# A change to a kernel

A Trainium2 kernel in Tile. Each change is traced through the code before it is run; then its result is given, and at the end why.

## The inputs

From the reference program:

~~~python
D_MODEL = 1024
BATCH = 1
SEQ = 256
DEPTH = 2
GRID_W = 64
CTX_LEN = 256
EPS = 1e-6
ROPE_BASE = 10000.0
Q_BLOCK = 128
MLA_HEADS = 8
MLA_Q_RANK = 256
MLA_KV_RANK = 256
MLA_NOPE = 64
MLA_ROPE = 32
MLA_V = 64
MLA_SCALE = (MLA_NOPE + MLA_ROPE) ** -0.5
DIFF_HEADS = 4
DIFF_DH = 64
SWA_HEADS = 8
SWA_KV_HEADS = 2
SWA_DH = 64
WINDOW = 128
SWA_BLOCK = WINDOW
D_FF = -(-8 * D_MODEL // (3 * 256)) * 256
N_BRANCH = 3
BRANCH_A = MLA_HEADS * MLA_V
BRANCH_B = DIFF_HEADS * 2 * DIFF_DH
BRANCH_C = SWA_HEADS * SWA_DH
KV_SPLITS = (MLA_KV_RANK, MLA_ROPE, 2 * DIFF_HEADS * DIFF_DH, DIFF_HEADS * 2 * DIFF_DH,
             SWA_KV_HEADS * SWA_DH, SWA_KV_HEADS * SWA_DH)
Q_SPLITS = (MLA_Q_RANK, 2 * DIFF_HEADS * DIFF_DH, SWA_HEADS * SWA_DH, N_BRANCH * D_MODEL)
KV_WIDTH = sum(KV_SPLITS)
IN_WIDTH = KV_WIDTH + sum(Q_SPLITS)
kernel_name = 'hybrid_mla_diff_swa_prefix_dit'
_drawn_inputs = setup_inputs
def setup_inputs(seed: int = 0) -> dict:
    key = jax.random.key(seed)
    ks = iter(jax.random.split(key, 32))
    L, D = DEPTH, D_MODEL
    def nrm(shape, std=1.0):
        return jax.random.normal(next(ks), shape, jnp.float32) * std
    def w(shape, fan_in, gain=1.0):
        return nrm(shape, gain * fan_in ** -0.5)
    def gain_vec(shape):
        return 1.0 + nrm(shape, 0.05)
    return {
        'x': nrm((BATCH, SEQ, D)),
        'c': nrm((BATCH, D)),
        'ctx': nrm((BATCH, CTX_LEN, D)),
        'c_ctx': nrm((D,)),
        'w_ada': w((L, D, 6 * D), D, 0.5),
        'b_ada': nrm((L, 6 * D), 0.05),
        'attn_pre_norm': gain_vec((L, D)),
        'attn_post_norm': gain_vec((L, D)),
        'ffn_pre_norm': gain_vec((L, D)),
        'ffn_post_norm': gain_vec((L, D)),
        'w_in': w((L, D, IN_WIDTH), D),
        'mla_q_norm': gain_vec((L, MLA_Q_RANK)),
        'w_uq': w((L, MLA_Q_RANK, MLA_HEADS * (MLA_NOPE + MLA_ROPE)), MLA_Q_RANK),
        'mla_kv_norm': gain_vec((L, MLA_KV_RANK)),
        'w_ukv': w((L, MLA_KV_RANK, MLA_HEADS * (MLA_NOPE + MLA_V)), MLA_KV_RANK),
        'diff_lambda': nrm((L, 4, DIFF_DH), 0.1),
        'diff_norm': gain_vec((L, 2 * DIFF_DH)),
        'swa_sink': nrm((L, SWA_HEADS), 0.5),
        'w_branch_a': w((L, BRANCH_A, D), BRANCH_A),
        'w_branch_b': w((L, BRANCH_B, D), BRANCH_B),
        'w_branch_c': w((L, BRANCH_C, D), BRANCH_C),
        'w_o': w((L, D, D), D),
        'w_gate_up': w((L, D, 2 * D_FF), D),
        'w_down': w((L, D_FF, D), D_FF),
    }
def setup_inputs(seed=0):
    import zlib
    import numpy as np
    out = dict(_drawn_inputs(seed))
    spreads = {}
    factors = {'ffn_post_norm': 2.788,
     'mla_q_norm': 8.0,
     'mla_kv_norm': 7.331,
     'diff_lambda': 6.965,
     'swa_sink': 200.0,
     'diff_norm': 8.0,
     'w_branch_c': 3.836}
    for name, (base, spread) in spreads.items():
        noise = np.random.default_rng([zlib.crc32(name.encode()), seed]).standard_normal(out[name].shape)
        drawn = base * np.exp(spread * noise) if base else spread * noise
        out[name] = jnp.asarray(drawn.astype(out[name].dtype))
    for name, factor in factors.items():
        out[name] = (out[name] * factor).astype(out[name].dtype)
    return out
~~~

## The kernel

This version passes the check below. Parts that the changes do not touch are left out, as marked.

~~~python
import math
from contextlib import ExitStack
import numpy as np
import concourse.bass as bass
import concourse.tile as tile
from concourse import mybir
from concourse._compat import with_exitstack
F32 = mybir.dt.float32
F32R = mybir.dt.float32r
BF16 = mybir.dt.bfloat16
AF = mybir.ActivationFunctionType
ALU = mybir.AluOpType
AX = mybir.AxisListType
PSUM = bass.MemoryType.PSUM
DRAM = bass.MemoryType.DRAM
P = 128
D = 1024
KD = D // P
NTOK = 256
DEPTH = 2
EPS = 1e-6
GRID_W = 64
ROPE_BASE = 10000.0
MLA_SCALE = 96.0 ** -0.5
DFF = 2816
NF = DFF // P
MASKED = -1.0e30
O_CKV, O_KR, O_DK, O_DV, O_SK, O_SV = 0, 256, 288, 800, 1312, 1440
O_CQ, O_DQ, O_SQ, O_G = 1568, 1824, 2336, 2848
CA = 128 + 2
CB = 256 * 5
def _angles(axis_dim):
    r = np.repeat(np.arange(NTOK // GRID_W, dtype=np.float32), GRID_W)
    col = np.tile(np.arange(GRID_W, dtype=np.float32), NTOK // GRID_W)
    e = -np.arange(0, axis_dim, 2, dtype=np.float32) / np.float32(axis_dim)
    inv = np.power(np.float64(ROPE_BASE), e.astype(np.float64)).astype(np.float32)
    return r[None, :] * inv[:, None], col[None, :] * inv[:, None]
def _rope_tables(d):
    ang = _angles(d // 2)
    n = d // 4
    c, s = [], []
    for a in ang:
        cs, sn = np.cos(a.astype(np.float64)), np.sin(a.astype(np.float64))
        c += [cs, cs]
        s += [-sn, sn]
    return np.concatenate(c).astype(np.float32), np.concatenate(s).astype(np.float32)
def _constants():
# ... lines 48 to 54 left out
    b[:, 0:256] = np.tile(c64, (2, 1))
    b[:, 256:512] = np.tile(s64, (2, 1))
# ... lines 57 to 64 left out
    def __init__(self, blocks, compute, tag=""):
        self.blocks, self.compute, self.tag = blocks, compute, tag
@with_exitstack
def trunk(ctx: ExitStack, tc: tile.TileContext, x, c, cx, c_ctx, w_ada, b_ada, attn_pre, attn_post,
# ... lines 69 to 71 left out
    cp = ctx.enter_context(tc.tile_pool(name="cp", bufs=1))
    wp = ctx.enter_context(tc.tile_pool(name="wp", bufs=2))
    bp = ctx.enter_context(tc.tile_pool(name="bp", bufs=1))
    sp = ctx.enter_context(tc.tile_pool(name="sp", bufs=2))
    pp = ctx.enter_context(tc.tile_pool(name="pp", bufs=1, space=PSUM))
    dp = ctx.enter_context(tc.tile_pool(name="dp", bufs=1, space=DRAM))
    ctx.enter_context(tc.manual_schedule())
    BANKS = {"g": 4, "S": 2, "T": 1, "V": 1}
    def bank(tag="g"):
        return pp.tile([P, 512], F32, tag=tag, bufs=BANKS[tag], name=f"ps{tag}")
    def s8(shape, dt, name):
        return bp.tile(shape, dt, tag="s8", bufs=11, name=name)
    def small(shape, name, bufs=3, dt=F32):
        return sp.tile(shape, dt, tag=name, bufs=bufs, name=name)
    def work():
        return sp.tile([P, 512], F32, tag="w2", bufs=7, name="work")
    ca = cp.tile([P, CA], F32, name="ca")
    nc.sync.dma_start(ca, const_a)
    ident, sel_f = ca[:, 0:128], ca[:, 128:130]
    vr = cp.tile([64, P], F32, name="vr")
    nc.vector.memset(vr, 0.0)
    VC, VAP, VFP, VQ, VKV, VDN = 0, 16, 32, 48, 52, 56
    nc.sync.dma_start(vr[VC:VC + 8], c.rearrange("o (t p) -> (o t) p", p=P))
    nc.sync.dma_start(vr[VC + 8:VC + 16], c_ctx.rearrange("(t p) -> t p", p=P))
    nc.gpsimd.dma_start(vr[VAP:VAP + 16], attn_pre.rearrange("l (t p) -> (l t) p", p=P))
    nc.gpsimd.dma_start(vr[VFP:VFP + 16], ffn_pre.rearrange("l (t p) -> (l t) p", p=P))
    nc.gpsimd.dma_start(vr[VQ:VQ + 4], q_norm.rearrange("l (t p) -> (l t) p", p=P))
    nc.gpsimd.dma_start(vr[VKV:VKV + 4], kv_norm.rearrange("l (t p) -> (l t) p", p=P))
    nc.gpsimd.dma_start(vr[VDN:VDN + 2], diff_norm)
    br = cp.tile([96, P], F32, name="br")
    nc.gpsimd.dma_start(br, b_ada.rearrange("l (t p) -> (l t) p", p=P))
    mhalf = cp.tile([P, 4], F32, name="mhalf")
    nc.gpsimd.memset(mhalf, -0.5)
    ones = cp.tile([P, P], F32, name="ones")
    nc.gpsimd.memset(ones, 1.0)
    def split_into(hi, lo, src, scale=None):
        if scale is None:
            nc.scalar.copy(hi, src)
            nc.vector.tensor_tensor(lo, src, hi.bitcast(F32), ALU.subtract)
        else:
            nc.scalar.activation(hi, src, AF.Copy, scale=scale)
            nc.vector.scalar_tensor_tensor(lo, src, scale, hi.bitcast(F32), ALU.mult, ALU.subtract)
    NHL, NRAW = 3, 3
    units, flat, state = [], [], {"load": 0, "split": 0, "next": 0}
    def W(src, k, n, scale=None, keep=False, pieces=None):
        return {"src": pieces or [src], "k": k, "n": n, "scale": scale, "keep": keep}
    def add(blocks, compute, tag=""):
        u = Unit(blocks, compute, tag)
        units.append(u)
        for b in blocks:
            b["unit"] = u
            flat.append(b)
    def do_load(b):
        r = wp.tile([P, 1024], F32, tag="raw", bufs=NRAW, name="raw")
        b["raw"] = r[:, :b["k"] * b["n"]].rearrange("p (k n) -> p k n", k=b["k"])
        off = 0
        for s in b["src"]:
            n = s.shape[-1]
            nc.sync.dma_start(b["raw"][:, :, off:off + n], s.rearrange("(k p) n -> p k n", p=P))
            off += n
    def do_split(b):
        k, n = b["k"], b["n"]
        if b["keep"]:
            hl = s8([P, 2, 1024], F32R, "kept")
        else:
            hl = wp.tile([P, 2, 1024], F32R, tag="hl", bufs=NHL, name="hl")
        b["parts"] = [hl[:, i, :k * n].rearrange("p (k n) -> p k n", k=k) for i in range(2)]
        split_into(b["parts"][0], b["parts"][1], b.pop("raw"), b["scale"])
# ... lines 140 to 158 left out
    def run_unit():
        u = units[state["next"]]
        state["next"] += 1
        idx = flat.index(u.blocks[0]) if u.blocks else None
        if u.blocks:
            ahead(idx + len(u.blocks), sum(not b["keep"] for b in u.blocks), 2)
        yield from u.compute(*[b["parts"] for b in u.blocks])
    fill = {"D": None, "n": 0.0, "acc": 0.0}
    def fillers(cost):
        if fill["D"] is None:
            return
        fill["acc"] += cost * fill["n"]
        while fill["acc"] > 0:
            v = next(fill["D"], None)
            if v is None:
                fill["D"] = None
                return
            fill["acc"] -= v
    def flush():
        if fill["D"] is not None:
            for _ in fill["D"]:
                pass
        fill.update(D=None, acc=0.0)
    def start_fill(gen, rate):
        flush()
        fill.update(D=gen, n=rate, acc=0.0)
    def drive(n, side=None, ratio=1.0):
        acc = 0.0
        for _ in range(n):
            for cost in run_unit():
                fillers(cost)
                acc += cost * ratio
                while side is not None and acc > 0:
                    v = next(side, None)
                    if v is None:
                        side = None
                    else:
                        acc -= v
        if side is not None:
            for _ in side:
                pass
    def mm3(ps, a, b, asl, bsl, ks, first=True, last=True):
        for i, k in enumerate(ks):
            st, en = first and i == 0, last and i == len(ks) - 1
            nc.tensor.matmul(ps, lhsT=asl(a[0], k), rhs=bsl(b[0], k), start=st, stop=False)
            nc.tensor.matmul(ps, lhsT=asl(a[0], k), rhs=bsl(b[1], k), start=False, stop=False)
            nc.tensor.matmul(ps, lhsT=asl(a[1], k), rhs=bsl(b[0], k), start=False, stop=en)
            n = 1
            for s in ps.shape[1:]:
                n *= s
            yield 3 * n / 2400
    def now(gen):
        for _ in gen:
            pass
    def full(w, k):
        return w[:, k, :]
    def tok(t):
        return lambda w, k: w[:, k, t * P:(t + 1) * P]
    def cols(a, b):
        return lambda w, k: w[:, k, a:b]
    def rsqrt(ss, n, eps_n):
        r = small([P, n], f"rs{n}")
        nc.vector.tensor_scalar(r, ss, eps_n, None, ALU.add)
        o = small([P, n], f"rq{n}")
        nc.gpsimd.tensor_tensor(o, r, mhalf[:, :n], ALU.pow)
        return o
    def sumsq(src, ss):
        j = work().bitcast(BF16)[:, :src.shape[-1]]
        nc.scalar.activation(j, src, AF.Square, accum_out=ss)
    vt = cp.tile([P, 64], F32, name="vt")
    siluc = cp.tile([P, 32, KD], F32, name="siluc")
    nc.gpsimd.memset(siluc, 0.0)
    ps_ = bank("V")
    nc.tensor.transpose(ps_[:, :64], vr, ident[:64, :64])
    nc.vector.tensor_copy(vt, ps_[:, :64])
    nc.scalar.activation(siluc[:, 0:2, :], vt[:, VC:VC + 16].rearrange("p (s t) -> p s t", s=2), AF.Silu)
    bt = cp.tile([P, 96], F32, name="bt")
    ps_ = bank("V")
    nc.tensor.transpose(ps_[:, :96], br, ident[:96, :96])
    nc.vector.tensor_copy(bt, ps_[:, :96])
    mods = {}
    def mod_finish(l, kind, q, m, pv):
        ns = pv.shape[-1]
        o = l * 48 + kind * 8 + 2 * q
        b = bt[:, o:o + 2].rearrange("p (f o) -> p f o", o=1).to_broadcast([P, 2, ns])
        mq = m[:, 2 * q:2 * q + 2, :ns]
        nc.vector.tensor_tensor(mq, pv, b, ALU.add)
        if kind in (1, 4):
            off = (VAP if kind == 1 else VFP) + 8 * l + 2 * q
            w = vt[:, off:off + 2].rearrange("p (f o) -> p f o", o=1).to_broadcast([P, 2, ns])
            nc.vector.scalar_tensor_tensor(mq, mq, 1.0, w, ALU.add, ALU.mult)
            nc.vector.tensor_scalar(mq, mq, 32.0, None, ALU.mult)
    def mod_tile(kind):
        return cp.tile([P, KD, 2], F32, tag=f"mod{kind}", name=f"mod{kind}")
    def ada_dve(l, kind, ns):
        gate = kind in (2, 5)
        m = bp.tile([P, 2, D], F32, tag="gw", bufs=1, name="gw") if gate else mod_tile(kind)
        mods[l, kind] = m
        src = w_ada[l]
        def raw(q, h):
            w = sp.tile([P, 4, 256], F32, tag="xt", bufs=2, name="aw")
            c0 = kind * D + q * 256
            nc.sync.dma_start(w, src[h * 512:(h + 1) * 512, c0:c0 + 256].rearrange("(k p) n -> p k n", p=P))
            return w
        nxt = raw(0, 0)
        for q in range(4):
            acc = sp.tile([P, 2, 256], F32, tag="acc", bufs=1, name="acc")
            if gate:
                bw = sp.tile([P, 2, 256], F32, tag="bw", bufs=1, name="bw")
                post = attn_post if kind == 2 else ffn_post
                c0 = kind * D + q * 256
                nc.gpsimd.dma_start(bw[:, 0], b_ada[l:l + 1, c0:c0 + 256].to_broadcast([P, 256]))
                nc.gpsimd.dma_start(bw[:, 1], post[l:l + 1, q * 256:(q + 1) * 256].to_broadcast([P, 256]))
            for h in range(2):
                w = nxt
                if (q, h) != (3, 1):
                    nxt = raw(q + h, 1 - h)
                for k in range(4):
                    for s in range(ns):
                        sc = siluc[:, s, 4 * h + k:4 * h + k + 1]
                        if h == 0 and k == 0:
                            nc.vector.tensor_scalar(acc[:, s], w[:, k], sc, None, ALU.mult)
                        else:
                            nc.vector.scalar_tensor_tensor(acc[:, s], w[:, k], sc, acc[:, s], ALU.mult, ALU.add)
                    yield 0.34 * ns
            ps = bank("T")
            if gate:
                for s in range(ns):
                    nc.tensor.matmul(ps[:, s * 256:(s + 1) * 256], lhsT=ones, rhs=acc[:, s], start=True, stop=True)
                pv = ps[:, :256 * ns].rearrange("p (s n) -> p s n", s=ns)
                mq = m[:, :ns, q * 256:(q + 1) * 256]
                nc.vector.tensor_tensor(mq, pv, bw[:, 0:1].to_broadcast([P, ns, 256]), ALU.add)
                for s in range(ns):
                    nc.vector.scalar_tensor_tensor(mq[:, s], mq[:, s], 32.0, bw[:, 1], ALU.mult, ALU.mult)
            else:
                for f in range(2):
                    for s in range(ns):
                        nc.tensor.matmul(ps[:, f * ns + s:f * ns + s + 1], lhsT=acc[:, s, f * P:(f + 1) * P],
                                         rhs=ones[:, 0:1], start=True, stop=True)
                mod_finish(l, kind, q, m, ps[:, :2 * ns].rearrange("p (f s) -> p f s", s=ns))
            yield 0.3
    def chain(*gens):
        for g in gens:
            yield from g
    cur = {}
    for t in range(4):
        src = cx if t < 2 else x
        cur[t] = src[0, (t % 2) * P:(t % 2 + 1) * P, :]
    def hT_tiles():
        return [bp.tile([P, KD, 512], F32R, tag="hT", bufs=2, name="hT") for _ in range(2)]
    def load_x(t):
        xt = sp.tile([P, D], F32, tag="xt", bufs=2, name="xt")
        nc.gpsimd.dma_start(xt, cur[t])
        return xt
    def normed(xt):
        ss = small([P, 1], "ssn")
        sumsq(xt, ss)
        r = rsqrt(ss, 1, D * EPS)
        xn = []
        for b in range(2):
            xn.append(work())
            nc.vector.tensor_scalar(xn[b], xt[:, b * 512:(b + 1) * 512], r, None, ALU.mult)
        return xn
    def transposed(xn, tag="T"):
        ps = bank(tag)
        for k in range(4):
            nc.tensor.transpose(ps[:, k * P:(k + 1) * P], xn[:, k * P:(k + 1) * P], ident)
        return ps.rearrange("p (k n) -> p k n", k=4)
    def modulate_T(xn, t, hT, col, ms, mb):
        s = 1 if t < 2 else 0
        for b in range(2):
            pv = transposed(xn[b])
            f = work().rearrange("p (k n) -> p k n", k=4)
            ks = slice(4 * b, 4 * b + 4)
            if b == 0:
                nc.vector.tensor_tensor(f, pv, ms[:, ks, s:s + 1].to_broadcast([P, 4, P]), ALU.mult)
                nc.gpsimd.tensor_tensor(f, f, mb[:, ks, s:s + 1].to_broadcast([P, 4, P]), ALU.add)
            else:
                for k in range(4):
                    nc.scalar.activation(f[:, k, :], pv[:, k, :], AF.Identity,
                                         scale=ms[:, 4 + k, s:s + 1], bias=mb[:, 4 + k, s:s + 1])
            split_into(hT[0][:, ks, col:col + P], hT[1][:, ks, col:col + P], f)
            yield 0.43
    def add_residual(t, ys, ss, gw, xt):
        s = 1 if t < 2 else 0
        for h in range(2):
            if (t, h) not in ss:
                ss[t, h] = small([P, 1], "ssy", bufs=8)
                sumsq(ys[h], ss[t, h])
        sm = small([P, 1], "smy")
        nc.vector.tensor_scalar(sm, ss[t, 0], ss[t, 1], D * EPS, ALU.add, ALU.add)
        r = small([P, 1], "ry")
        nc.gpsimd.tensor_tensor(r, sm, mhalf[:, :1], ALU.pow)
        for h, y in enumerate(ys):
            hs = slice(h * 512, (h + 1) * 512)
            yt = work()
            nc.vector.scalar_tensor_tensor(yt, y, r, gw[:, s, hs], ALU.mult, ALU.mult)
            (nc.gpsimd if h == 0 else nc.vector).tensor_tensor(xt[:, hs], xt[:, hs], yt, ALU.add)
    zT = [s8([P, 4, 512], F32, "zT") for _ in range(2)]
    xts = [load_x(0), load_x(1)]
    aws = {}
    def ada_load(kind, q):
        w = s8([P, 2, 4, 256], F32, "aw")
        for h in range(2):
            nc.sync.dma_start(w[:, h], w_ada[0, h * 512:(h + 1) * 512, kind * D + q * 256:kind * D + (q + 1) * 256]
                              .rearrange("(k p) n -> p k n", p=P))
        aws[kind, q] = w
    for q in range(4):
        for kind in (1, 0):
            ada_load(kind, q)
    cb = cp.tile([P, CB], F32, name="cb")
    nc.gpsimd.dma_start(cb, const_b)
    c64, s64 = cb[:, 0:256], cb[:, 256:512]
    c32, s32 = cb[:, 768:1024], cb[:, 1024:1280]
    identr = cp.tile([P, P], F32R, name="identr")
    nc.vector.tensor_copy(identr, ident)
    maskr = cp.tile([P, 2, P], F32R, name="maskr")
    nc.vector.tensor_copy(maskr, cb[:, 512:768].rearrange("p (a b) -> p a b", a=2))
    sink = cp.tile([P, DEPTH * 8], F32, name="sink")
    nc.gpsimd.dma_start(sink, swa_sink.rearrange("l h -> (l h)").rearrange("(o n) -> o n", o=1).to_broadcast([P, DEPTH * 8]))
    nsink = cp.tile([P, DEPTH * 8], F32, name="nsink")
    nc.vector.tensor_scalar(nsink, sink, -1.0, None, ALU.mult)
    for t in range(4):
        xn = normed(xts[t])
        if t < 2:
            xts.append(load_x(t + 2))
        for b in range(2):
            pv = transposed(xn[b], "g")
            dst = zT[b][:, :, t * P:(t + 1) * P]
            if b:
                nc.scalar.copy(dst, pv)
            else:
                nc.vector.tensor_copy(dst, pv)
    hT = hT_tiles()
    mods[0, 1], mods[0, 0] = mod_tile(1), mod_tile(0)
    for q in range(4):
        for kind in (1, 0):
            w = aws[kind, q]
            ps = bank("S")
            for k in range(KD):
                j = 32 * (k % 4)
                nc.tensor.matmul(ps[j:j + 32, :256], lhsT=siluc[:, :, k], rhs=w[:, k // 4, k % 4, :], start=k < 4, stop=k >= 4)
            asb = work()[:, :256]
            nc.vector.tensor_copy(asb, ps[:, :256])
            ps = bank("V")
            for f in range(2):
                nc.tensor.matmul(ps[:, 2 * f:2 * f + 2], lhsT=asb[:, f * P:(f + 1) * P], rhs=sel_f, start=True, stop=True)
            mod_finish(0, kind, q, mods[0, kind], ps[:, :4].rearrange("p (f s) -> p f s", s=2))
        for k in (2 * q, 2 * q + 1):
            f = work()
            for s in range(2):
                cs = slice(256 * (1 - s), 256 * (2 - s))
                nc.vector.tensor_scalar(f[:, cs], zT[k // 4][:, k % 4, cs], mods[0, 1][:, k, s:s + 1], mods[0, 0][:, k, s:s + 1],
                                        ALU.mult, ALU.add)
            split_into(hT[0][:, k], hT[1][:, k], f)
    SH16 = [i ^ 16 for i in range(32)]
    SH8 = [i ^ 8 for i in range(32)]
    def rope(dst, ps, rows, cos, sin, mask):
        n = ps.shape[-1]
        sh = sp.tile([P, 256], F32, tag="rsh", bufs=2, name="rsh")[rows, :n]
        t1 = sp.tile([P, 256], F32, tag="rt1", bufs=2, name="rt1")[rows, :n]
        nc.vector.stream_shuffle(sh, ps, mask)
        nc.vector.tensor_tensor(t1, ps, cos[rows], ALU.mult)
        nc.gpsimd.tensor_tensor(sh, sh, sin[rows], ALU.mult)
        nc.gpsimd.tensor_tensor(dst, t1, sh, ALU.add)
    def attend(steps):
        n = len(steps)
        for j in range(n + 4):
            if 0 <= j - 4 < n:
                steps[j - 4].get("F", lambda: None)()
            if j < n:
                steps[j]["S"]()
            if 0 <= j - 1 < n:
                steps[j - 1]["E"]()
            yield steps[j]["cost"][0] if j < n else 0.2
            if 0 <= j - 2 < n and "T" in steps[j - 2]:
                steps[j - 2]["T"]()
                yield steps[j - 2]["cost"][1]
            if 0 <= j - 3 < n and "V" in steps[j - 3]:
                steps[j - 3]["V"]()
                yield steps[j - 3]["cost"][2]
    def softmax_exp(st, ps, nk, sm, nm, floor=None):
        nc.vector.tensor_reduce(nm, ps[:, :nk], AX.X, ALU.max, negate=True)
        if floor is not None:
            nc.vector.tensor_scalar(nm, nm, floor, None, ALU.min)
        st["p"] = work()
        nc.scalar.activation(st["p"][:, :nk], ps[:, :nk], AF.Exp, bias=nm, accum_out=sm)
    def p_T(st, nk, act):
        pt = bank("T")
        for k in range(nk // P):
            nc.tensor.transpose(pt[:, k * P:(k + 1) * P], st["p"][:, k * P:(k + 1) * P], ident)
        st["pT"] = work()
        if act:
            nc.scalar.copy(st["pT"][:, :nk], pt[:, :nk])
        else:
            nc.vector.tensor_copy(st["pT"][:, :nk], pt[:, :nk])
    def weigh(st, nk, av, v):
        n = nk // P
        for k in range(n):
            nc.tensor.matmul(av, lhsT=st["pT"][:, k * P:(k + 1) * P], rhs=v(k), start=k == 0, stop=k == n - 1)
    def out_T(o, f, oT, qts, scale=None):
        pt = bank("T")
        for i, t in enumerate(qts):
            nc.tensor.transpose(pt[:, i * P:(i + 1) * P], o[:, t], ident)
        n = P * len(qts)
        split_into(oT[0][:, f, 512 - n:512], oT[1][:, f, 512 - n:512], pt[:, :n], scale)
    L = [{} for _ in range(DEPTH)]
    L[0]["hT"] = hT
    def head64_steps(l, env, bn, qk, v, floor, mask):
        qts, nq = env["qts"], len(env["qts"])
        steps = []
        for h in range(8):
            hs = {}
            for i, t in enumerate(qts):
                nk = 256 if t < 2 else 512
                st = {"cost": (nk * 4 / 2400, nk / P * 0.107, nk / P * 0.107)}
                def S(st=st, h=h, t=t, nk=nk, i=i, hs=hs):
                    if i == 0:
                        hs["sm"], hs["nm"] = small([P, 4], "sm"), small([P, 4], "nm")
                    st["ps"] = bank("S")
                    q, k = qk(h, t, nk)
                    m = mask(t)
                    nc.tensor.matmul(st["ps"][:, :nk], lhsT=q, rhs=k, start=True, stop=m is None)
                    if m is not None:
                        nc.tensor.matmul(st["ps"][:, m[0] * P:(m[0] + 1) * P], lhsT=identr, rhs=maskr[:, m[1], :], start=False, stop=True)
                def E(st=st, h=h, nk=nk, i=i, hs=hs):
                    softmax_exp(st, st["ps"], nk, hs["sm"][:, i:i + 1], hs["nm"][:, i:i + 1], floor and floor(h))
                def T(st=st, nk=nk, i=i):
                    p_T(st, nk, i % 2)
                def V(st=st, h=h, nk=nk, i=i, hs=hs):
                    if i == 0:
                        hs["av"] = bank("V")
                    weigh(st, nk, hs["av"][:, i * 64:(i + 1) * 64], lambda k: v(h, k))
                    if i < nq - 1:
                        return
                    if floor is not None:
                        es = small([P, 4], "es")
                        nc.scalar.activation(es[:, :nq], hs["nm"][:, :nq], AF.Exp, bias=sink[:, l * 8 + h:l * 8 + h + 1])
                        nc.vector.tensor_tensor(hs["sm"][:, :nq], hs["sm"][:, :nq], es[:, :nq], ALU.add)
                    rs = small([P, 4], "rsm")
                    nc.vector.reciprocal(rs[:, :nq], hs["sm"][:, :nq])
                    if h % 2 == 0:
                        env["o", bn] = work().rearrange("p (t e) -> p t e", e=P)
                    nc.vector.tensor_tensor(env["o", bn][:, qts[0]:4, (h % 2) * 64:(h % 2 + 1) * 64],
                                            hs["av"][:, :64 * nq].rearrange("p (t e) -> p t e", e=64),
                                            rs[:, :nq].rearrange("p (t o) -> p t o", o=1).to_broadcast([P, nq, 64]), ALU.mult)
                st.update(S=S, E=E, T=T, V=V)
                if h % 2 and i == nq - 1:
                    st["F"] = lambda h=h: out_T(env["o", bn], h // 2, env["oT", bn], qts)
                steps.append(st)
        return steps
    def diff_steps(l, env):
        qts, nq = env["qts"], len(env["qts"])
        steps = []
# ... lines 513 to 520 left out
                    def S(st=st, h=h, t=t, nk=nk, m=m):
                        rows = slice(64 * m, 64 * m + 64)
                        st["ps"] = bank("S")
                        nc.tensor.matmul(st["ps"][:, :nk], lhsT=env["dqT"][rows, h, t * P:(t + 1) * P], rhs=env["dkT"][rows, h, 0:nk],
                                         start=True, stop=True)
                    def E(st=st, nk=nk, m=m, pair=pair):
                        if m == 0:
                            pair["sm"] = small([P, 2], "sm2")
                        softmax_exp(st, st["ps"], nk, pair["sm"][:, m:m + 1], small([P, 1], "nmd", bufs=4))
                        if m == 0:
                            return
                        rs = small([P, 2], "rsd")
                        nc.vector.reciprocal(rs, pair["sm"])
                        nc.vector.tensor_tensor(rs[:, 1:2], rs[:, 1:2], env["lam"], ALU.mult)
                        p0, p1 = pair[0]["p"], pair[1]["p"]
                        nc.vector.tensor_scalar(p1[:, :nk], p1[:, :nk], rs[:, 1:2], None, ALU.mult)
                        nc.vector.scalar_tensor_tensor(p1[:, :nk], p0[:, :nk], rs[:, 0:1], p1[:, :nk], ALU.mult, ALU.subtract)
                    st.update(S=S, E=E)
                    if m == 1:
                        def T(st=st, nk=nk):
                            p_T(st, nk, 1)
# ... lines 542 to 561 left out
    def mixers(l):
# ... lines 563 to 565 left out
        NQ = 512 - TQ0
        qts = env["qts"] = [2, 3] if last else [0, 1, 2, 3]
        wl = w_in[l]
        def norm_T(ps, n, t, dst, wcol, extra=None):
            ss = small([P, 1], "ssn")
            sumsq(ps[:, :256], ss)
# ... lines 572 to 590 left out
        def kr_out(t, ps):
            dst = env["krT"][64:96, t * P:(t + 1) * P]
            if t < 2:
                nc.scalar.copy(dst, ps)
            else:
                cs = slice((t - 2) * P, (t - 1) * P)
                rope(dst, ps, slice(64, 96), c32[:, cs], s32[:, cs], SH8)
        def two_part(tag):
            t_ = s8([P, 2, 2, 512], F32R, tag)
            return [t_[:, 0], t_[:, 1]]
        CK = ((0, 3), (3, 6), (6, 8))
        def later(gens):
            for g in gens:
                next(g, None)
# ... lines 605 to 623 left out
            def ckv1(*parts):
                env["ckvT"], env["krT"] = two_part("ckvT"), s8([P, 512], F32, "krT")
                for t in range(4):
                    ps = bank()
                    for j, (k0, k1) in enumerate(CK):
                        yield from mm3(ps[:, :288], [a[:, k0:k1] for a in env["hT"]], parts[j], tok(t), full, range(k1 - k0), j == 0, j == 2)
                    env["nt", t] = norm_T(ps, 288, t, env["ckvT"], 2, kr_out)
                    next(env["nt", t])
                    if t:
                        next(env["nt", t - 1])
            add([W(wl[k0 * P:k1 * P, 0:288], k1 - k0, 288) for k0, k1 in CK], ckv1, "ckv")
        def cq(*parts):
            env["cqT"] = two_part("cqT")
            for i, t in enumerate(qts):
                ps = bank()
                for j in range(2):
                    yield from mm3(ps[:, :256], [a[:, 4 * j:4 * j + 4] for a in env["hT"]], parts[j], tok(t), full, range(4), j == 0, j == 1)
                env["nq", t] = norm_T(ps, 256, t, env["cqT"], 0)
                next(env["nq", t])
                next(env["nt", 3] if i == 0 else env["nq", qts[i - 1]])
        add([W(wl[512 * j:512 * j + 512, O_CQ:O_CQ + 256], 4, 256) for j in range(2)], cq, "cq")
        def proj_T(parts, dst, n0, do_scale=None):
            ps = bank()
            n = 512 - n0
            yield from mm3(ps[:, :n], parts, env["hT"], full, cols(n0, 512), range(KD))
            if n0 == 0:
                nc.scalar.copy(dst[:, 0:256], ps[:, 0:256])
            rope(dst[:, 256:512], ps[:, n - 256:n], slice(0, P), c64, s64, SH16)
        def dkq(name, i, n0):
            def f(parts):
                if i == 0:
                    env[name] = s8([P, 4, 512], F32, name)
                yield from proj_T(parts, env[name][:, i, :], n0)
                if name == "dkT" and i == 0:
                    next(env["nq", 3])
            return f
# ... lines 660 to 678 left out
        def uq(g):
            def f(parts):
                qT = env["qT", g] = s8([P, 4, 512], F32, "qT")
                for h in range(4):
                    ps = bank()
                    yield from mm3(ps[:96, :NQ], parts, env["cqT"], cols(h * 96, (h + 1) * 96), cols(TQ0, 512), range(2))
                    if not last:
                        nc.scalar.copy(qT[0:96, h, 0:256], ps[0:96, 0:256])
                    nc.scalar.copy(qT[0:64, h, 256:512], ps[0:64, NQ - 256:NQ])
                    rope(qT[64:96, h, 256:512], ps[64:96, NQ - 256:NQ], slice(64, 96), c32, s32, SH8)
            return f
# ... lines 690 to 694 left out
        def sk(parts):
            env["sx"] = s8([P, 2, 512], F32, "sx")
            yield from proj_T(parts, env["sx"][:, 0], 0)
        def sv(parts):
            ps = bank()
            yield from mm3(ps, parts, env["hT"], full, full, range(KD))
            vT = work()
            nc.scalar.copy(vT, ps)
            env["vT"] = vT
        def sv_T():
            pt = bank()
            for t in range(4):
                nc.tensor.transpose(pt[:, t * P:(t + 1) * P], env["vT"][:, t * P:(t + 1) * P], ident)
            nc.scalar.copy(env["sx"][:, 1], pt)
        add([W(wl[:, O_SK:O_SK + P], KD, P)], sk, "sk")
        add([W(wl[:, O_SV:O_SV + P], KD, P)], sv, "sv")
        def sq(i):
            def f(parts):
                if i == 0:
                    env["sqT"] = s8([P, 4, 512], F32, "sqT")
                yield from proj_T(parts, env["sqT"][:, i, :], TQ0)
                if i == 0:
                    sv_T()
            return f
# ... lines 719 to 722 left out
            def f(parts):
                if j == 0:
                    env["dv"] = s8([P, 4, 512], F32, "dv")
                    env["pv"] = [bank() for _ in range(4)]
                for t in range(4):
                    yield from mm3(env["pv"][t], [a[:, 2 * j:2 * j + 2] for a in env["hT"]], parts, tok(t), full, range(2), j == 0, j == 3)
                    if j == 3:
                        if t % 2:
                            nc.scalar.copy(env["dv"][:, t], env["pv"][t])
                        else:
                            nc.vector.tensor_copy(env["dv"][:, t], env["pv"][t])
# ... lines 734 to 736 left out
        def gate(i):
            def f(parts):
                ps = bank()
                yield from mm3(ps[:, :NQ], parts, env["hT"], full, cols(TQ0, 512), range(KD))
                env["gt", i % 2] = work()[:, :NQ]
                nc.scalar.activation(env["gt", i % 2], ps[:, :NQ], AF.Tanh, scale=0.5)
            return f
# ... lines 744 to 786 left out
        def post(t):
            xt = env["xt"][t]
            add_residual(t, env["y", t], {}, mods[l, 2], xt)
            xd = dp.tile([P, D], F32, name=f"xd{l}_{t}")
# ... lines 791 to 803 left out
        def gu(i, g):
            def f(parts):
                ps = env["gu", g] = bank()
                yield from mm3(ps[:, :NQ], parts, env["hF"], full, cols(0, NQ), range(KD))
                if g:
                    gu_out(i, env["gu", 0], env["gu", 1])
            return f
        def gu_first(*parts):
            h = NQ // 2
            pss = [bank() for _ in range(4)]
            for hf in range(2):
                for j in range(4):
                    yield from mm3(pss[j][:, hf * h:hf * h + h], parts[j], env["hF"], full, cols(hf * h, hf * h + h), range(KD))
                    if hf and j % 2:
                        gu_out(j // 2, pss[j - 1], pss[j])
        def gu_out(i, pg, pu):
            if i % 2 == 0:
                env["aT"] = s8([P, 2, 2, 512], F32R, "aT")
            aT = env["aT"]
            sg = work()[:, :NQ]
            nc.scalar.activation(sg, pg[:, :NQ], AF.Silu)
            nc.vector.tensor_tensor(sg, sg, pu[:, :NQ], ALU.mult)
            split_into(aT[:, i % 2, 0, :NQ], aT[:, i % 2, 1, :NQ], sg)
            env["a", i] = [aT[:, i % 2, j, :] for j in range(2)]
        for i in range(NF):
            for g in range(2):
                add([W(w_gu[l][:, DFF * g + P * i:DFF * g + P * (i + 1)], KD, P)], gu(i, g), "gu")
        KO = 14
        def down(hf, k):
            def f(parts):
                if k == 0:
                    for t, tag in zip(qts, "gggg" if hf == 0 else "TSSV"):
                        env["y", t, hf] = bank(tag)
                for i, t in enumerate(qts):
                    for j in range(2):
                        yield from mm3(env["y", t, hf], [a[:, i * P:(i + 1) * P] for a in env["a", k + j]],
                                       [w[:, j, :] for w in parts], lambda w, k_: w, lambda w, k_: w, [0], k + j == 0,
                                       hf == 0 and k + j == NF - 1)
                if hf == 0 and k == NF - 2:
                    env["ssy"] = {}
                    for t in qts:
                        env["ssy"][t, 0] = small([P, 1], "ssy", bufs=8)
                        sumsq(env["y", t, 0], env["ssy"][t, 0])
            return f
        def down_last(t):
            def f(*parts):
                i = qts.index(t)
                if i == 0:
                    env["dl"] = parts
                    env["xt"] = {q: load_x(q) for q in qts[:2]}
                for k in range(KO, NF):
                    yield from mm3(env["y", t, 1], [a[:, i * P:(i + 1) * P] for a in env["a", k]],
                                   [w[:, k % 2, :] for w in env["dl"][(k - KO) // 2]], lambda w, k_: w, lambda w, k_: w, [0],
                                   False, k == NF - 1)
                env["ch", t] = post2(t)
                next(env["ch", t])
            return f
        def post2(t):
            xt = env["xt"][t]
            add_residual(t, [env["y", t, 0], env["y", t, 1]], env["ssy"], mods[l, 5], xt)
            i = qts.index(t)
            if last:
                nc.sync.dma_start(out[0, (t - 2) * P:(t - 1) * P, :], xt)
                yield 0
                return
            if t >= 2:
                xd = dp.tile([P, D], F32, name=f"xe{l}_{t}")
                nc.gpsimd.dma_start(xd, xt)
                cur[t] = xd
            xn = normed(xt)
            if i + 2 < len(qts):
                env["xt"][qts[i + 2]] = load_x(qts[i + 2])
            if i == 0:
                L[l + 1]["hT"] = hT_tiles()
            yield 0
            yield from modulate_T(xn, t, L[l + 1]["hT"], t * P, mods[l + 1, 1], mods[l + 1, 0])
        for hf in range(2):
            for k in range(0, NF if hf == 0 else KO, 2):
                add([W(w_dn[l][k * P:(k + 2) * P, hf * 512:(hf + 1) * 512], 2, 512)], down(hf, k), "dn")
        blocks = [W(w_dn[l][k * P:(k + 2) * P, 512:1024], 2, 512, keep=True) for k in range(KO, NF, 2)]
        for t in qts:
            add(blocks if t == qts[0] else [], down_last(t), "dl")
    def prepare(l):
        env = L[l]
        lam_init = 0.8 - 0.6 * math.exp(-0.3 * l)
        dl = work()[:, :256].rearrange("p (a b) -> p a b", a=4)
        nc.gpsimd.dma_start(dl, diff_lambda[l:l + 1].to_broadcast([P, 4, 64]))
        dpr = work()[:, :128].rearrange("p (a b) -> p a b", a=2)
        nc.vector.tensor_tensor(dpr, dl[:, 0::2, :], dl[:, 1::2, :], ALU.mult)
        dsm = small([P, 2], "dsm", bufs=1)
        nc.vector.tensor_reduce(dsm, dpr, AX.X, ALU.add)
        dex = small([P, 2], "dex", bufs=1)
        nc.scalar.activation(dex, dsm, AF.Exp)
        lam = env["lam"] = small([P, 1], "lam", bufs=2)
        nc.vector.tensor_scalar(lam, dex[:, 0:1], dex[:, 1:2], lam_init, ALU.subtract, ALU.add)
        dnw = env["dnw"] = small([P, 1], "dnw", bufs=2)
        nc.vector.tensor_scalar(dnw, vt[:, VDN + l:VDN + l + 1], (1.0 - lam_init) * math.sqrt(128.0), None, ALU.mult)
        qnw = env["qnw"] = small([P, 4], "qnw", bufs=2)
        nc.vector.tensor_scalar(qnw[:, 0:2], vt[:, VQ + 2 * l:VQ + 2 * l + 2], 16.0 * MLA_SCALE, None, ALU.mult)
        nc.vector.tensor_scalar(qnw[:, 2:4], vt[:, VKV + 2 * l:VKV + 2 * l + 2], 16.0, None, ALU.mult)
    for l in range(DEPTH):
        prepare(l)
        mixers(l)
    def oT_tiles(env, bn):
        env["oT", bn] = [s8([P, 4, 512], F32R, "oT") for _ in range(2)]
    def count(tags):
        n = state["next"]
        while n < len(units) and units[n].tag in tags:
            n += 1
        return n - state["next"]
    for l in range(DEPTH):
        env = L[l]
        last = l == DEPTH - 1
        qts = env["qts"]
        if l == 0:
            drive(count(("ckv", "cq")))
            start_fill(chain(ada_dve(0, 4, 2), ada_dve(0, 3, 2), ada_dve(0, 2, 2)), 0.25)
        else:
            prev = L[l - 1]["ch", 3]
            def tail_chain():
                yield from prev
            drive(1, tail_chain(), 0.2)
            drive(1)
            start_fill(ada_dve(1, 2, 1), 0.1)
        drive(count(("dk",)) + 2)
        oT_tiles(env, "a")
        f1 = count(("ukv", "uq", "dq", "sk", "sv", "sq", "dv"))
        mla = head64_steps(l, env, "a", lambda h, t, nk: (env["qT", h // 4][0:96, h % 4, t * P:(t + 1) * P],
                                                        env["kT", h // 4][0:96, h % 4, 0:nk]),
                           lambda h, k: env["mv"][:, k, h * 64:(h + 1) * 64], None, lambda t: None)
        drive(f1, attend(mla), 0.55)
        oT_tiles(env, "b")
        drive(12, attend(diff_steps(l, env)), 0.65)
        oT_tiles(env, "c")
        def swa_qk(h, t, nk):
            rows = slice(64 * (h // 4), 64 * (h // 4) + 64)
            return env["sqT"][rows, h % 4, t * P:(t + 1) * P], env["sx"][rows, 0, 0:nk]
        swa = head64_steps(l, env, "c", swa_qk, lambda h, k: env["sx"][:, 1, k * P + 64 * (h // 4):k * P + 64 * (h // 4) + 64],
                           lambda h: nsink[:, l * 8 + h:l * 8 + h + 1], lambda t: {2: (3, 0), 3: (2, 1)}.get(t))
        drive(12, attend(swa), 0.7)
        drive(12)
        flush()
        for i, t in enumerate(qts):
            side = L[l]["ch", qts[i - 1]] if i else None
            def delayed(g, n):
                for _ in range(n):
                    yield 0.2
                yield from g
            drive(1, delayed(side, 7) if side else None, 0.25)
        if not last:
            start_fill(chain(ada_dve(0, 5, 2), ada_dve(1, 1, 2), ada_dve(1, 0, 2), ada_dve(1, 4, 1), ada_dve(1, 3, 1)), 0.3)
        else:
            start_fill(ada_dve(1, 5, 1), 0.1)
        for _ in env["ch", qts[-1]]:
            pass
        drive(count(("gu",)))
        drive(NF // 2)
        flush()
        drive(count(("dn",)))
        for i, t in enumerate(qts):
            side = None
            drive(1)
            if not last and i >= 1:
                for _ in env["ch", qts[i - 1]]:
                    pass
    for _ in L[DEPTH - 1]["ch", 3]:
        pass
_INS = ["x", "c", "ctx", "c_ctx", "w_ada", "b_ada", "attn_pre_norm", "attn_post_norm", "ffn_pre_norm",
        "ffn_post_norm", "w_in", "mla_q_norm", "w_uq", "mla_kv_norm", "w_ukv", "diff_lambda", "diff_norm",
        "swa_sink", "w_branch_a", "w_branch_b", "w_branch_c", "w_o", "w_gate_up", "w_down"]
def kernel(**inputs):
# ... lines 975 to 978 left out
    for name, a in [(n, inputs[n]) for n in _INS] + list(zip(("const_a", "const_b"), _constants())):
        a = np.ascontiguousarray(a)
        arrays[f"in_{name}"] = a
        args.append(nc.dram_tensor(f"in_{name}", a.shape, mybir.dt.from_np(a.dtype), kind="ExternalInput").ap())
    args.append(nc.dram_tensor("out_x", (1, NTOK, D), F32, kind="ExternalOutput").ap())
# ... lines 984 to 988 left out
~~~

## The check

Each version is built for the chip and then run in the instruction-level simulator with its race detector on. The run must end, and the outputs must be finite and agree with the reference within bounds. A version can fail by a data race, a semaphore race, a deadlock, NaN or inf, wrong values, a read of memory that it has not written, or a refusal by the build. The simulator fills memory that was never written with NaN and refuses most reads of bytes that still belong to an earlier tile. Tile gives a tile its slot at its first write; tiles of one tag take their slots in the order in which the code first writes them, while other ready work may be reordered; a deadlock over slots is found when the kernel is built.

## Change 1, to the kernel above

~~~diff
--- before.py
+++ after.py
@@ -88,18 +88,19 @@
     ca = cp.tile([P, CA], F32, name="ca")
     nc.sync.dma_start(ca, const_a)
     ident, sel_f = ca[:, 0:128], ca[:, 128:130]
+    vc = cp.tile([16, P], F32, name="vc")
+    nc.scalar.dma_start(vc[0:8], c.rearrange("o (t p) -> (o t) p", p=P))
+    nc.scalar.dma_start(vc[8:16], c_ctx.rearrange("(t p) -> t p", p=P))
     vr = cp.tile([64, P], F32, name="vr")
     nc.vector.memset(vr, 0.0)
-    VC, VAP, VFP, VQ, VKV, VDN = 0, 16, 32, 48, 52, 56
-    nc.sync.dma_start(vr[VC:VC + 8], c.rearrange("o (t p) -> (o t) p", p=P))
-    nc.sync.dma_start(vr[VC + 8:VC + 16], c_ctx.rearrange("(t p) -> t p", p=P))
-    nc.gpsimd.dma_start(vr[VAP:VAP + 16], attn_pre.rearrange("l (t p) -> (l t) p", p=P))
+    VAP, VFP, VQ, VKV, VDN = 0, 16, 32, 36, 40
+    br = cp.tile([96, P], F32, name="br")
+    nc.scalar.dma_start(br, b_ada.rearrange("l (t p) -> (l t) p", p=P))
+    nc.scalar.dma_start(vr[VAP:VAP + 16], attn_pre.rearrange("l (t p) -> (l t) p", p=P))
     nc.gpsimd.dma_start(vr[VFP:VFP + 16], ffn_pre.rearrange("l (t p) -> (l t) p", p=P))
     nc.gpsimd.dma_start(vr[VQ:VQ + 4], q_norm.rearrange("l (t p) -> (l t) p", p=P))
     nc.gpsimd.dma_start(vr[VKV:VKV + 4], kv_norm.rearrange("l (t p) -> (l t) p", p=P))
     nc.gpsimd.dma_start(vr[VDN:VDN + 2], diff_norm)
-    br = cp.tile([96, P], F32, name="br")
-    nc.gpsimd.dma_start(br, b_ada.rearrange("l (t p) -> (l t) p", p=P))
     mhalf = cp.tile([P, 4], F32, name="mhalf")
     nc.gpsimd.memset(mhalf, -0.5)
     ones = cp.tile([P, P], F32, name="ones")
@@ -225,17 +226,19 @@
     def sumsq(src, ss):
         j = work().bitcast(BF16)[:, :src.shape[-1]]
         nc.scalar.activation(j, src, AF.Square, accum_out=ss)
-    vt = cp.tile([P, 64], F32, name="vt")
     siluc = cp.tile([P, 32, KD], F32, name="siluc")
     nc.gpsimd.memset(siluc, 0.0)
     ps_ = bank("V")
-    nc.tensor.transpose(ps_[:, :64], vr, ident[:64, :64])
-    nc.vector.tensor_copy(vt, ps_[:, :64])
-    nc.scalar.activation(siluc[:, 0:2, :], vt[:, VC:VC + 16].rearrange("p (s t) -> p s t", s=2), AF.Silu)
+    nc.tensor.transpose(ps_[:, :16], vc, ident[:16, :16])
+    nc.scalar.activation(siluc[:, 0:2, :], ps_[:, :16].rearrange("p (s t) -> p s t", s=2), AF.Silu)
+    vt = cp.tile([P, 64], F32, name="vt")
     bt = cp.tile([P, 96], F32, name="bt")
-    ps_ = bank("V")
-    nc.tensor.transpose(ps_[:, :96], br, ident[:96, :96])
-    nc.vector.tensor_copy(bt, ps_[:, :96])
+    def vectors():
+        ps_ = bank("V")
+        nc.tensor.transpose(ps_[:, :96], br, ident[:96, :96])
+        nc.tensor.transpose(ps_[:, 128:192], vr, ident[:64, :64])
+        nc.vector.tensor_copy(bt, ps_[:, :96])
+        nc.vector.tensor_copy(vt, ps_[:, 128:192])
     mods = {}
     def mod_finish(l, kind, q, m, pv):
         ns = pv.shape[-1]
@@ -281,6 +284,8 @@
                         else:
                             nc.vector.scalar_tensor_tensor(acc[:, s], w[:, k], sc, acc[:, s], ALU.mult, ALU.add)
                     yield 0.34 * ns
+            yield 0.7
+            yield 0.7
             ps = bank("T")
             if gate:
                 for s in range(ns):
@@ -354,8 +359,8 @@
             yt = work()
             nc.vector.scalar_tensor_tensor(yt, y, r, gw[:, s, hs], ALU.mult, ALU.mult)
             (nc.gpsimd if h == 0 else nc.vector).tensor_tensor(xt[:, hs], xt[:, hs], yt, ALU.add)
+    xts = [sp.tile([P, D], F32, tag="xt", bufs=2, name="xt") for _ in range(2)] + [s8([P, D], F32, "xs") for _ in range(2)]
     zT = [s8([P, 4, 512], F32, "zT") for _ in range(2)]
-    xts = [load_x(0), load_x(1)]
     aws = {}
     def ada_load(kind, q):
         w = s8([P, 2, 4, 256], F32, "aw")
@@ -363,47 +368,52 @@
             nc.sync.dma_start(w[:, h], w_ada[0, h * 512:(h + 1) * 512, kind * D + q * 256:kind * D + (q + 1) * 256]
                               .rearrange("(k p) n -> p k n", p=P))
         aws[kind, q] = w
+    for t in range(4):
+        nc.sync.dma_start(xts[t], cur[t])
+        if t == 1:
+            ada_load(1, 0)
     for q in range(4):
         for kind in (1, 0):
-            ada_load(kind, q)
+            if (kind, q) != (1, 0):
+                if q < 3:
+                    ada_load(kind, q)
     cb = cp.tile([P, CB], F32, name="cb")
     nc.gpsimd.dma_start(cb, const_b)
     c64, s64 = cb[:, 0:256], cb[:, 256:512]
     c32, s32 = cb[:, 768:1024], cb[:, 1024:1280]
     identr = cp.tile([P, P], F32R, name="identr")
-    nc.vector.tensor_copy(identr, ident)
     maskr = cp.tile([P, 2, P], F32R, name="maskr")
-    nc.vector.tensor_copy(maskr, cb[:, 512:768].rearrange("p (a b) -> p a b", a=2))
     sink = cp.tile([P, DEPTH * 8], F32, name="sink")
     nc.gpsimd.dma_start(sink, swa_sink.rearrange("l h -> (l h)").rearrange("(o n) -> o n", o=1).to_broadcast([P, DEPTH * 8]))
     nsink = cp.tile([P, DEPTH * 8], F32, name="nsink")
-    nc.vector.tensor_scalar(nsink, sink, -1.0, None, ALU.mult)
-    for t in range(4):
-        xn = normed(xts[t])
-        if t < 2:
-            xts.append(load_x(t + 2))
-        for b in range(2):
-            pv = transposed(xn[b], "g")
-            dst = zT[b][:, :, t * P:(t + 1) * P]
-            if b:
-                nc.scalar.copy(dst, pv)
-            else:
-                nc.vector.tensor_copy(dst, pv)
     hT = hT_tiles()
     mods[0, 1], mods[0, 0] = mod_tile(1), mod_tile(0)
-    for q in range(4):
-        for kind in (1, 0):
-            w = aws[kind, q]
-            ps = bank("S")
-            for k in range(KD):
-                j = 32 * (k % 4)
-                nc.tensor.matmul(ps[j:j + 32, :256], lhsT=siluc[:, :, k], rhs=w[:, k // 4, k % 4, :], start=k < 4, stop=k >= 4)
-            asb = work()[:, :256]
-            nc.vector.tensor_copy(asb, ps[:, :256])
-            ps = bank("V")
-            for f in range(2):
-                nc.tensor.matmul(ps[:, 2 * f:2 * f + 2], lhsT=asb[:, f * P:(f + 1) * P], rhs=sel_f, start=True, stop=True)
-            mod_finish(0, kind, q, mods[0, kind], ps[:, :4].rearrange("p (f s) -> p f s", s=2))
+    def first_norm():
+        for t in range(4):
+            xn = normed(xts[t])
+            for b in range(2):
+                pv = transposed(xn[b], "g")
+                dst = zT[b][:, :, t * P:(t + 1) * P]
+                if b:
+                    nc.scalar.copy(dst, pv)
+                else:
+                    nc.vector.tensor_copy(dst, pv)
+            yield
+    def ada_mm(kind, q):
+        w = aws.pop((kind, q))
+        ps = bank("S")
+        for k in range(KD):
+            j = 32 * (k % 4)
+            nc.tensor.matmul(ps[j:j + 32, :256], lhsT=siluc[:, :, k], rhs=w[:, k // 4, k % 4, :], start=k < 4, stop=k >= 4)
+        asb = work()[:, :256]
+        nc.vector.tensor_copy(asb, ps[:, :256])
+        return asb
+    def ada_sel(kind, q, asb):
+        ps = bank("V")
+        for f in range(2):
+            nc.tensor.matmul(ps[:, 2 * f:2 * f + 2], lhsT=asb[:, f * P:(f + 1) * P], rhs=sel_f, start=True, stop=True)
+        mod_finish(0, kind, q, mods[0, kind], ps[:, :4].rearrange("p (f s) -> p f s", s=2))
+    def first_modulate(q):
         for k in (2 * q, 2 * q + 1):
             f = work()
             for s in range(2):
@@ -411,6 +421,29 @@
                 nc.vector.tensor_scalar(f[:, cs], zT[k // 4][:, k % 4, cs], mods[0, 1][:, k, s:s + 1], mods[0, 0][:, k, s:s + 1],
                                         ALU.mult, ALU.add)
             split_into(hT[0][:, k], hT[1][:, k], f)
+    def start():
+        fn = first_norm()
+        next(fn)
+        for q in range(4):
+            a1 = ada_mm(1, q)
+            if q == 0:
+                vectors()
+                next(fn)
+            a0 = ada_mm(0, q)
+            ada_sel(1, q, a1)
+            if q == 0:
+                next(fn)
+                for kind in (1, 0):
+                    ada_load(kind, 3)
+            ada_sel(0, q, a0)
+            if q == 0:
+                next(fn)
+            first_modulate(q)
+            if q:
+                drive(1)
+        nc.vector.tensor_copy(identr, ident)
+        nc.vector.tensor_copy(maskr, cb[:, 512:768].rearrange("p (a b) -> p a b", a=2))
+        nc.vector.tensor_scalar(nsink, sink, -1.0, None, ALU.mult)
     SH16 = [i ^ 16 for i in range(32)]
     SH8 = [i ^ 8 for i in range(32)]
     def rope(dst, ps, rows, cos, sin, mask):
@@ -423,9 +456,9 @@
         nc.gpsimd.tensor_tensor(dst, t1, sh, ALU.add)
     def attend(steps):
         n = len(steps)
-        for j in range(n + 4):
-            if 0 <= j - 4 < n:
-                steps[j - 4].get("F", lambda: None)()
+        for j in range(n + 5):
+            if 0 <= j - 5 < n:
+                steps[j - 5].get("F", lambda: None)()
             if j < n:
                 steps[j]["S"]()
             if 0 <= j - 1 < n:
@@ -916,6 +949,7 @@
         last = l == DEPTH - 1
         qts = env["qts"]
         if l == 0:
+            start()
             drive(count(("ckv", "cq")))
             start_fill(chain(ada_dve(0, 4, 2), ada_dve(0, 3, 2), ada_dve(0, 2, 2)), 0.25)
         else:
~~~

### Trace

1. The diff, hunk by hunk.
 - Head: new tile `vc` [16,128] takes c and c_ctx. Offsets become VAP, VFP, VQ, VKV, VDN = 0, 16, 32, 36, 40. `br`, `vc` and attn_pre load from the scalar queue.
 - Silu now reads PSUM bank "V" directly. `vt` and `bt` are only declared, and their filling moves into a function `vectors()`.
 - `ada_dve` gets two extra yields before `bank("T")`.
 - `xts` becomes two "xt" tiles plus two `s8` tiles "xs", loaded from sync. Six of eight `aw` loads are early.
 - The first norm, the ada matmuls, the selection and the modulation become `first_norm`, `ada_mm`, `ada_sel` and `first_modulate`. The copies to `identr`, `maskr` and `nsink` are postponed.
 - New `start()` interleaves these with `drive(1)`.
 - `attend` runs F at j-5, over n+5 trips.
 - `start()` is called in the final loop at l == 0.

2. Offsets: do rows of `vr` overlap? attn_pre has 2*8 = 16 rows, 0..15. ffn_pre takes 16..31, q_norm 32..35, kv_norm 36..39, diff_norm 40..41. The memset covers all 64 rows. `mod_finish` at l=1, q=3, kind 4 reads VFP+8+6 = 30..31, inside ffn_pre. No overlap.

3. Silu path: `nc.tensor.transpose(ps_[:, :16], vc, ident[:16, :16])` turns [16,128] into [128,16]. Columns 0..7 are c and 8..15 are c_ctx, matching `(s t)` with s=2. ScalarE may read PSUM. `siluc` was memset on gpsimd and is overwritten at 0:2 on scalar; Tile adds that wait. This is sound.

4. `vectors()`: does the second transpose, at 128:192, harm the first, at 0:96, in one bank? The Trainium skill's PSUM page says `first_mm` clears written-bits and not data. Nothing accumulates here, so both results stay. The two vector copies read disjoint columns, 96 into `bt` and 64 into `vt`. The body is correct wherever it is called.

5. When is `vectors()` called? Its only call is in `start()`, under `if q == 0`. `start()` is called only by `if l == 0: start()` in the last `for l in range(DEPTH)` loop. The readers of `bt` and `vt` are as follows.
 - `mod_finish(0, ...)` through `ada_sel(1, 0, a1)` comes after `vectors()` in `start()`, so it is ordered.
 - `mod_finish` through `ada_dve` runs only once `start_fill` has followed `start()`, so it is ordered.
 - `prepare(l)` contains `nc.vector.tensor_scalar(dnw, vt[:, VDN + l:VDN + l + 1], ...)`, then `qnw[:, 0:2]` from `vt[:, VQ + 2*l:...]` and `qnw[:, 2:4]` from `vt[:, VKV + 2*l:...]`.

6. Where does `prepare` stand? It is no generator: it has no yield, so its instructions are emitted at the call. The call is `for l in range(DEPTH): prepare(l); mixers(l)`, placed before `oT_tiles`, `count` and the final loop. The diff touches none of these lines. Trip l=0 reads vt column 40, then 32..33, then 36..37. Trip l=1 reads column 41, then 34..35, then 38..39. Only after both trips does the final loop reach `start()`, and inside it `ada_mm(1, 0)` and `vectors()`.

7. Is there any other earlier writer of `vt`? The removed line `nc.vector.tensor_copy(vt, ps_[:, :64])` stood near the top and was that writer. The remaining one is `nc.vector.tensor_copy(vt, ps_[:, 128:192])` in `vectors()`. The tile is `cp.tile([P, 64], F32, name="vt")`, with its own name and no shared slot. Dependencies follow the order of emission: a write emitted later becomes a write after the read and cannot feed it. So six reads, three per layer, meet bytes that nothing has written. The tile does not even have a slot at that point, as its first write is still to come. This is certain on every schedule.

8. The other readers in `prepare`: `dl` is filled by its own DMA, and `dpr`, `dsm`, `dex` and `lam` come from it. They do not depend on `start()`. `mixers(l)` mostly defines functions and calls `add`; parts are left out, but nothing printed there emits a read of `bt`.

9. Postponed constants: `identr`, `maskr` and `nsink` are read only in S closures and the `floor` lambda, which run in `attend` after `start()`. `const_b` is loaded before. These close.

10. Slots of `s8` (11): in write order aw(1,0), xs, xs, then five aw make 8, the two `zT` 10, aw(1,3) 11. aw(0,3) is the twelfth, and by then aw(1,0) has had its last read in `ada_mm(1, 0)`. Its slot can be released. No cycle arises from it.

11. `work` slots (7) in `start()`: a1 is held over one `next(fn)` (three tiles) and a0, so at most 5 are live. a0 is held over another three. This fits.

12. `drive(1)` at q=1,2,3: modulation has then reached k = 0..3, 0..5 and 0..7, against CK ranges (0,3), (3,6), (6,8). The layer-0 `ckv` units are left out; with one unit per range the reads are covered. Those banks are "g", while `start()` uses "S" and "V" between.

13. `attend` with lag 5: F of step s runs first in trip s+5. For nq = 2 the next `env["o", bn]` is assigned by V of step s+2, in trip s+5 after F. For nq = 4 it is s+4, in trip s+7. The last F is at trip n+4, inside range(n+5). The diff steps' F is left out.

14. `ada_dve` yields: `acc` has one slot and no other user, and `flush()` still drains before `mods[l, 2]` is used. Only timing changes.

15. Weighing: everything checked closes except steps 5 to 7. The forecast is that the reads of `vt` in `prepare` are met as reads of never-written memory. Were they allowed through, NaN in `dnw` and `qnw` would follow, but the unwritten read comes first.

Verdict before the run: it reads memory that it has not written, or goes out of bounds (chance of passing: 3 in 100).

### Result

The version read memory that it had not written, or went out of bounds.

~~~text
RuntimeError: Attempt to read data for sbuf tensor vt_97 (id: 13) accessed memory that's uninitialized
~~~

## Trying a fix

Steps 5 to 7 found this: `vt_97`, tensor id 13 in the message, is the tile `vt` that `prepare` reads before `vectors()` is emitted. The three `vt` reads per layer must follow `vectors()`; deferring only those keeps the tiles available to `mixers(l)`.

~~~diff
--- before.py
+++ after.py
@@ -429,4 +429,6 @@
             if q == 0:
                 vectors()
+                for e in L:
+                    e["norm_weights"]()
                 next(fn)
             a0 = ada_mm(0, q)
@@ -931,8 +933,10 @@
         nc.vector.tensor_scalar(lam, dex[:, 0:1], dex[:, 1:2], lam_init, ALU.subtract, ALU.add)
         dnw = env["dnw"] = small([P, 1], "dnw", bufs=2)
-        nc.vector.tensor_scalar(dnw, vt[:, VDN + l:VDN + l + 1], (1.0 - lam_init) * math.sqrt(128.0), None, ALU.mult)
         qnw = env["qnw"] = small([P, 4], "qnw", bufs=2)
-        nc.vector.tensor_scalar(qnw[:, 0:2], vt[:, VQ + 2 * l:VQ + 2 * l + 2], 16.0 * MLA_SCALE, None, ALU.mult)
-        nc.vector.tensor_scalar(qnw[:, 2:4], vt[:, VKV + 2 * l:VKV + 2 * l + 2], 16.0, None, ALU.mult)
+        def norm_weights():
+            nc.vector.tensor_scalar(dnw, vt[:, VDN + l:VDN + l + 1], (1.0 - lam_init) * math.sqrt(128.0), None, ALU.mult)
+            nc.vector.tensor_scalar(qnw[:, 0:2], vt[:, VQ + 2 * l:VQ + 2 * l + 2], 16.0 * MLA_SCALE, None, ALU.mult)
+            nc.vector.tensor_scalar(qnw[:, 2:4], vt[:, VKV + 2 * l:VKV + 2 * l + 2], 16.0, None, ALU.mult)
+        env["norm_weights"] = norm_weights
     for l in range(DEPTH):
         prepare(l)
~~~

All six reads now follow the write of `vt` and precede the first `drive(1)`, at q = 1, so `dnw` and `qnw` are ready for the units. Each tag still has two slots for two layers, written in layer order, and no space is added. The remaining risk is a second fault in the reordered start, such as a slot wait or a left-out reader of a postponed constant; the trace's printed counts make that unlikely. Chance of passing: 84 in 100.

The patched version passed the check.

The run confirms that the reads of `vt` now follow its write and that no second fault shows in the simulator; the patched version was not run on a chip. The patch cures the fault and takes back no line of change 1. It gives up only the early place of the six vector instructions, now emitted before the second `next(fn)`. The printed code shows no other reader of `vt` or `bt` ahead of `vectors()`. The readers of `dnw` and `qnw` stand in left-out lines, so that these are ready for the units rests on the passing run, not on printed code.

## Why change 1 failed

The rule comes from the code: a read must be emitted after the write that fills its bytes, and a helper without a yield emits at its call. In the first kernel `nc.vector.tensor_copy(vt, ps_[:, :64])` stood above every reader.

A chip would be harmed too, by the code: `dnw` and `qnw` would be scaled from whatever bytes lay in `vt`, and nothing in the printed code recomputes them (not run).

The trace in hindsight. Steps 5 to 7 decided the case and hold. The message confirms an unwritten read of `vt`; the NaN that step 15 puts behind it was not run. The slot order in step 10 and the lag in step 13 also recount. The patched version leaves those lines alone and passes, which settles the doubts over slots, lag and postponed constants for the simulator only. Step 12 rested on left-out layer-0 `ckv` units, and step 13 left the diff steps' F open.

To carry over. When a change moves the write of a tile into a function called later, list every reader of that tile, including helpers that emit at once from untouched lines, and compare the place of each call with the place of the new write.
